# A change to a kernel

A Trainium2 kernel in Tile. Each change is traced through the code before it is run; then its result is given, and at the end why.

## The inputs

From the reference program:

~~~python
D_MODEL = 1024
BATCH = 1
SEQ = 1024
DEPTH = 1
GRID_W = 64
CTX_LEN = 256
H_A = 8
KV_A = 2
G_A = H_A // KV_A
DH_A = 64
WINDOW = 128
BLOCK = 128
BAND = BLOCK + 2 * WINDOW
H_B = 8
NOPE_B = 64
ROPE_B = 32
V_B = 64
Q_RANK = 384
KV_RANK = 256
MLA_SCALE = (NOPE_B + ROPE_B) ** -0.5
W_QA = H_A * DH_A
W_KA = KV_A * DH_A
W_VA = KV_A * DH_A
IN_WIDTHS = (W_QA, W_KA, W_VA, Q_RANK, KV_RANK, ROPE_B)
IN_DIM = sum(IN_WIDTHS)
SPLIT_POINTS = tuple(int(v) for v in np.cumsum(IN_WIDTHS)[:-1])
MIX_DIM = H_A * DH_A + H_B * V_B
N_EXPERTS = 16
CAP_FACTOR = 2
D_FF = 512
ROPE_BASE = 10000.0
EPS = 1e-6
kernel_name = "hybrid_swa_mla_ec_moe_dit"
_drawn_inputs = setup_inputs
def setup_inputs(seed: int = 0) -> dict:
    key = jax.random.key(seed)
    ks = jax.random.split(key, 20)
    f32 = jnp.float32
    L = DEPTH
    def nrm(k, shape, scale):
        return jax.random.normal(k, shape, f32) * scale
    return {
        "x": nrm(ks[0], (BATCH, SEQ, D_MODEL), 1.0),
        "c": nrm(ks[1], (BATCH, D_MODEL), 1.0),
        "ctx": nrm(ks[2], (BATCH, CTX_LEN, D_MODEL), 1.0),
        "c_ctx": nrm(ks[3], (D_MODEL,), 1.0),
        "w_mod": nrm(ks[4], (L, D_MODEL, 6 * D_MODEL), 0.5 * D_MODEL ** -0.5),
        "b_mod": nrm(ks[5], (L, 6 * D_MODEL), 0.01),
        "norm_attn": 1.0 + nrm(ks[6], (L, D_MODEL), 0.02),
        "norm_ffn": 1.0 + nrm(ks[7], (L, D_MODEL), 0.02),
        "w_in": nrm(ks[8], (L, D_MODEL, IN_DIM), D_MODEL ** -0.5),
        "sink": nrm(ks[9], (L, H_A), 0.5),
        "q_norm": 1.0 + nrm(ks[10], (L, Q_RANK), 0.02),
        "kv_norm": 1.0 + nrm(ks[11], (L, KV_RANK), 0.02),
        "w_q_up": nrm(ks[12], (L, Q_RANK, H_B * (NOPE_B + ROPE_B)), Q_RANK ** -0.5),
        "w_kv_up": nrm(ks[13], (L, KV_RANK, H_B * (NOPE_B + V_B)), KV_RANK ** -0.5),
        "w_out": nrm(ks[14], (L, MIX_DIM, D_MODEL), MIX_DIM ** -0.5),
        "w_router": nrm(ks[15], (L, D_MODEL, N_EXPERTS), D_MODEL ** -0.5),
        "w_gate": nrm(ks[16], (L, N_EXPERTS, D_MODEL, D_FF), D_MODEL ** -0.5),
        "w_up": nrm(ks[17], (L, N_EXPERTS, D_MODEL, D_FF), D_MODEL ** -0.5),
        "w_down": nrm(ks[18], (L, N_EXPERTS, D_FF, D_MODEL), D_FF ** -0.5),
        "norm_final": 1.0 + nrm(ks[19], (D_MODEL,), 0.02),
    }
def setup_inputs(seed=0):
    import zlib
    import numpy as np
    out = dict(_drawn_inputs(seed))
    spreads = {}
    factors = {'ctx': 3.433,
     'b_mod': 8.0,
     'norm_attn': 8.0,
     'norm_ffn': 8.0,
     'sink': 8.0,
     'q_norm': 8.0,
     'kv_norm': 8.0,
     'w_q_up': 3.516,
     'norm_final': 2.836}
    for name, (base, spread) in spreads.items():
        noise = np.random.default_rng([zlib.crc32(name.encode()), seed]).standard_normal(out[name].shape)
        drawn = base * np.exp(spread * noise) if base else spread * noise
        out[name] = __import__('jax').numpy.asarray(drawn.astype(out[name].dtype))
    for name, factor in factors.items():
        out[name] = (out[name] * factor).astype(out[name].dtype)
    return out
~~~

## The kernel

This version passes the check below. Parts that the changes do not touch are left out, as marked.

~~~python
from contextlib import ExitStack
import numpy as np
import concourse.bass as bass
import concourse.tile as tile
from concourse import mybir
from concourse._compat import with_exitstack
from concourse.masks import make_identity
F32 = mybir.dt.float32
F32R = mybir.dt.float32r
BF = mybir.dt.bfloat16
I32 = mybir.dt.int32
AF = mybir.ActivationFunctionType
OP = mybir.AluOpType
# ... lines 14 to 16 left out
D = 1024
S = 1024
CL = 256
NT = 8
NCT = 2
NK = NT + NCT
WIN = 1440
HA = 8
HB = 8
SC_A = 0.125
SC_B = 96 ** -0.5
NE = 16
CAP = 128
DFF = 512
EPS = 1e-6
NEG = -1e30
def f32(ap):
    return ap.bitcast(F32)
def row(src, off, n, parts):
    return bass.AP(tensor=src.tensor, offset=src.offset + off, ap=[[0, parts], [1, n]])
@with_exitstack
def tile_backbone(ctx: ExitStack, tc, x, c, ctxt, c_ctx, w_mod, b_mod, norm_attn, norm_ffn, w_in,
# ... lines 39 to 44 left out
    wmr = w_mod.rearrange("l d e -> (l d) e")
    winr = w_in.rearrange("l d e -> (l d) e")
    outr = out.rearrange("b s d -> (b s) d")
    class Pool:
        def __init__(self, name, side="left", space=None):
            kw = dict(name=name, bufs=1, side=side, reuse_waits="tile")
            if space is not None:
                kw["space"] = space
            self.g = tc.tile_pool(**kw)
            self.p = self.g.__enter__()
        def tile(self, shape, dt, name, bufs=1, tag=None):
            return self.p.tile(shape, dt, name=name, tag=tag or name, bufs=bufs)
        def close(self):
            self.g.__exit__(None, None, None)
# ... lines 59 to 62 left out
    def copy(eng, o, i, scale=None):
# ... lines 64 to 70 left out
    def split(hi_eng, lo_eng, hi, lo, src):
        copy(hi_eng, hi, src)
        lo_eng.tensor_sub(lo, src, f32(hi))
# ... lines 74 to 80 left out
    con = Pool("con")
    ident = con.tile([128, 128], F32, "ident")
    make_identity(nc, ident)
    identb = con.tile([128, 128], BF, "identb")
    dve.tensor_copy(identb, ident)
    vc = con.tile([128, 21], F32, "vc")
    cs = con.tile([128, 2, 8], F32, "cs")
# ... lines 88 to 92 left out
    sinkb = con.tile([128, HA], F32, "sinkb")
    nc.sync.dma_start(out=sinkb, in_=row(sink, 0, HA, 128))
    sink8 = con.tile([128, HA], F32, "sink8")
    ones = con.tile([128, 128], F32, "ones")
    dve.memset(ones, 1.0)
    neghalf = con.tile([128, 1], F32, "neghalf")
    pool.memset(neghalf, -0.5)
    def rstd_of(p, ss, n):
        r = p.tile([128, 1], F32, "rstd", bufs=4)
        pool.tensor_scalar(r, ss, 1.0 / n, EPS, op0=OP.mult, op1=OP.add)
        pool.tensor_tensor(out=r, in0=r, in1=neghalf, op=OP.pow)
        return r
    p1b = Pool("p1b")
# ... lines 106 to 115 stand in the diff
    mq = p1a.tile([128, 3, 128], F32, "mq")
    mlr = p1a.tile([128, 2, 128], BF, "mlr")
    ph1 = Pool("ph1")
    shb = ph1.tile([128, D], F32, "shb")
    scb = ph1.tile([128, D], F32, "scb")
    ph1b = Pool("ph1b")
    wmp = Pool("wmp", side="right")
    psa = Pool("psa", space=PSUM)
    def bank(tag, shape=(128, 512)):
        return psa.tile(list(shape), F32, tag, bufs={"s": 3, "x": 2, "m": 3}[tag])
    qaf = qa.rearrange("p t e -> p (t e)")
    brow, mr = qaf[0:1, 0:2 * D], qaf[0:4, 2 * D:4 * D]
    nc.sync.dma_start(out=brow, in_=row(b_mod, 0, 2 * D, 1))
    pst = bank("m", (128, 21))
    pe.transpose(pst, vr, ident[:21, :21])
    act.activation(vc, pst, AF.Copy)
    csv = cs.rearrange("p a k -> p (a k)")
    act.activation(csv, vc[:, 0:16], AF.Exp, scale=-1.0)
    dve.tensor_scalar(csv, csv, 1.0, None, op0=OP.add)
    dve.reciprocal(csv, csv)
    dve.tensor_mul(csv, csv, vc[:, 0:16])
# ... lines 137 to 154 left out
    for k in range(8):
        wmh = wmp.tile([128, 2 * D], F32R, "wmh", bufs=2)
        wml = wmp.tile([128, 2 * D], F32R, "wml", bufs=2)
        for q in range(2):
            wm = ph1b.tile([128, D], F32, "wm", bufs=4, tag="big")
# ... lines 160 to 204 left out
    def trans(t):
        h, hh, hl = hT[t]
        for b in range(2):
            pt = bank("m").rearrange("p (a b) -> p a b", a=4)
            for j in range(4):
                kk = 4 * b + j
                pe.transpose(pt[:, j], h[:, kk * 128:(kk + 1) * 128], ident)
            split(act, dve, hh[:, 4 * b:4 * b + 4], hl[:, 4 * b:4 * b + 4], pt)
    def rope(dst, src, tab, w, nh, eng):
        n = w // 4
        t1 = ph1b.tile([128, 512], F32, "rt1")[:, :nh * w]
        t2 = ph1b.tile([128, 512], F32, "rt2")[:, :nh * w]
        s3 = src
        v = lambda a: a.rearrange("p (h w) -> p h w", w=w)
        dve.tensor_mul(v(t1), s3, tab[:, None, 0:w].to_broadcast([128, nh, w]))
        v5 = lambda a: a.rearrange("p h (a c n) -> p h a c n", a=2, c=2)
        s5 = v5(s3)
        t5 = v5(v(t2))
        sn = tab[:, w:2 * w].rearrange("p (a c n) -> p a c n", a=2, c=2)
        for cc in range(2):
# ... lines 225 to 227 left out
    def proj(ts, hook=None):
        pss = []
        for t in ts:
            lat = t < NT
            groups = [(0, 512), (512, 512), (1024, 416)] if lat else [(512, 256), (1152, 288)]
            pss.append((groups, [bank(g) for g in (("s", "s", "s") if t % 2 == 0 else ("x", "x", "m"))[:len(groups)]]))
        for k in range(8):
            if hook is not None:
                hook(k)
            for t, (groups, ps) in zip(ts, pss):
                h, hh, hl = hT[t]
                for m, (st, mv) in enumerate(((hh, wih), (hh, wil), (hl, wih))):
                    for (o, n), p in zip(groups, ps):
                        pe.matmul(p[:, :n], st[:, k], mv[k][:, o:o + n], start=(k == 0 and m == 0),
                                  stop=(k == 7 and m == 2))
        return [ps for _, ps in pss]
    def evac(t, ps):
        lat = t < NT
        kt = t + NCT if lat else t - NT
        pk = ps[1] if lat else ps[0]
        pz = ps[2] if lat else ps[1]
        act.activation(va[:, kt], pk[:, 128:256], AF.Copy)
        junk = ph1b.tile([128, 512], F32, "rt1")
# ... lines 251 to 276 left out
        wst_[i] = ph1b.tile([128, D], F32, "wst", bufs=4, tag="big")[:, :HW]
# ... lines 278 to 286 left out
    def late_consts():
        pool.memset(mq, 0.0)
        pool.affine_select(out=mq[:, 0], in_=mq[:, 0], pattern=[[1, 128]], compare_op=OP.is_ge, fill=NEG,
                           base=0, channel_multiplier=-1)
        pool.affine_select(out=mq[:, 2], in_=mq[:, 2], pattern=[[-1, 128]], compare_op=OP.is_ge, fill=NEG,
                           base=0, channel_multiplier=1)
# ... lines 293 to 311 left out
    trans(1)
    def hook(k):
# ... lines 314 to 318 left out
        if k == 7:
            nc.sync.dma_start(out=ra, in_=rope_a)
            nc.sync.dma_start(out=rb, in_=rope_b)
            load_x(2)
            load_x(3)
    ps01 = proj((0, 1), hook)
    for o in (0, D):
        for n in range(2):
            pb = bank("m", (1, 512))
            pe.matmul(pb, sel[:, 1:2], mr[:, o + n * 512:o + (n + 1) * 512], start=True, stop=True)
            act.activation(mr[0:1, o + n * 512:o + (n + 1) * 512], pb, AF.Copy)
    nc.sync.dma_start(out=mrd, in_=mr[0:1, :])
    front(2)
    trans(2)
    evac(0, ps01[0])
# ... lines 334 to 344 stand in the diff
        evac(t, ps)
# ... lines 346 to 365 stand in the diff
            if a_row is not None:
                e8 = pl.tile([128, 8], F32, "e8", bufs=3)
# ... lines 368 to 383 stand in the diff
            self.u = 0
        def add(self, u, f):
            self.at.setdefault(u, []).append(f)
        def run(self, units, emit_s, emit_pv, la):
            n = len(units)
            st = {}
            for u in range(n + la):
                self.u = u
                for f in self.at.pop(u, []):
                    f()
                if u < n:
                    st[u] = emit_s(u, units[u])
                if u >= la:
                    emit_pv(u - la, units[u - la], st.pop(u - la))
            for u in sorted(self.at):
# ... lines 399 to 451 stand in the diff
        hs = (2 * pair, 2 * pair + 1)
        steps = []
# ... lines 454 to 464 stand in the diff
            for j in range(4):
                pe.transpose(pt[:, j * 128:(j + 1) * 128],
                             qa[:, 4 * b + j, pair * 128:(pair + 1) * 128], ident)
            sl = slice(b * 512, (b + 1) * 512)
            a, bb = hs
            act.activation(q2[a][0:64, sl], pt[0:64], AF.Copy)
            act.activation(q2[a][64:128, sl], pt[0:64], AF.Copy)
            dve.tensor_sub(ql[a][0:64, sl], pt[0:64], f32(q2[a][0:64, sl]))
            act.activation(q2[bb][64:128, sl], pt[64:128], AF.Copy)
            act.activation(q2[bb][0:64, sl], pt[64:128], AF.Copy)
            dve.tensor_sub(ql[bb][0:64, sl], pt[64:128], f32(q2[bb][64:128, sl]))
        steps += [lambda: tr(0), lambda: tr(1)]
        def mxc(h, t):
            pm = bank("m").rearrange("p (a b) -> p a b", a=2)
            for j in range(2):
                pe.matmul(pm[:, j], q2[h][0:64, (t + j) * 128:(t + j + 1) * 128], kst[g][0:64, 0:256],
                          start=True, stop=True)
            dve.tensor_reduce(out=mx[h][:, t:t + 2, 0], in_=pm, axis=AX.X, op=OP.max)
        def mxb(h, t):
            j0, j1 = max(t - 1, 0), min(t + 2, NT)
            n = (j1 - j0) * 128
# ... lines 486 to 492 stand in the diff
                                     scale=1.0, scalar=-3e38, op0=OP.add, op1=OP.max,
                                     accum_out=mx[h][:, t, 1:2])
        for h in hs:
            for t in range(0, NT, 2):
                steps.append(lambda h=h, t=t: (mxc(h, t), mxb(h, t)))
                steps.append(lambda h=h, t=t: mxb(h, t + 1))
        def fin():
            for i, h in enumerate(hs):
# ... lines 501 to 513 stand in the diff
        for hf in range(2):
            lst = [(0, 512 * hf, 512 * hf + 512, None)]
            for j in range(NT):
                b0, b1 = max(j - 1, 4 * hf), min(j + 1, 4 * hf + 3)
                if b0 <= b1:
                    lst.append((NCT + j, b0 * 128, (b1 + 1) * 128, j))
            lst.append((1, 512 * hf, 512 * hf + 512, None))
            for i, (kc, q0, q1, j) in enumerate(lst):
# ... lines 522 to 529 stand in the diff
        for i, f in enumerate(steps):
            R.add(base + 2 + i * (per_pair - 10) // len(steps), f)
    xo = {}
    OU = {}
    def s_a(u, un):
        h, hf, kc, q0, q1, j, first, last = un
        g = h // 4
        q2, ql = QA[h]
        n = q1 - q0
        ps = bank("s")
        ks = slice(kc * 128, (kc + 1) * 128)
        masks = []
        if j is not None:
            for m, b in ((0, j + 1), (1, j - 1)):
                if q0 <= b * 128 < q1:
                    masks.append((m, b * 128 - q0))
        pe.matmul(ps[:, :n], kst[g][:, ks], q2[:, q0:q1], start=True, stop=False)
        pe.matmul(ps[:, :n], k1t[g][:, ks], ql[:, q0:q1], start=False, stop=not masks)
        for i, (m, o) in enumerate(masks):
            pe.matmul(ps[:, o:o + 128], identb, mlr[:, m], start=False, stop=i == len(masks) - 1)
        pf, ph, lo = softmax_parts(pa, ps, n, SC_A)
        (dve if u % 2 else pool).tensor_sub(lo[:, :n], pf[:, :n], f32(ph[:, :n]))
        return ph, lo
    def pv_a(u, un, pp):
        h, hf, kc, q0, q1, j, first, last = un
        g = h // 4
        ph, lo = pp
        n = q1 - q0
        if first:
            xo[h, hf] = bank("x", (65, 512))
        xx = xo[h, hf]
        o = q0 - 512 * hf
        pe.matmul(xx[:, o:o + n], vah[:, kc, g, 0:65], ph[:, :n], start=first, stop=False)
        pe.matmul(xx[0:64, o:o + n], vah[:, kc, g, 66:130], ph[:, :n], start=False, stop=False)
# ... lines 564 to 578 stand in the diff
            pe.matmul(pb, ones[:, 0:1], macc[j][:, n * 512:(n + 1) * 512], start=True, stop=True)
            act.activation(macc[j][0:1, n * 512:(n + 1) * 512], pb, AF.Copy)
# ... lines 581 to 701 stand in the diff
            if h % 2 == 0:
# ... lines 703 to 709 stand in the diff
        def vprep():
            src = vb[:, :, h * 64:(h + 1) * 64]
# ... lines 712 to 721 stand in the diff
                pe.transpose(pt[:96, j * 128:(j + 1) * 128], qb[:, 4 * b + j, h * 96:(h + 1) * 96], ident)
            sl = slice(b * 512, (b + 1) * 512)
            act.activation(st["q"][0:96, sl], pt[:96], AF.Copy)
            dve.tensor_sub(st["l"][:, sl], pt[:96], f32(st["q"][0:96, sl]))
        def mxp(t, j):
            pm = bank("m")
            pe.matmul(pm, st["q"][0:96, t * 128:(t + 1) * 128], kh[0:96, j * 512:(j + 1) * 512],
                      start=True, stop=True)
            dve.tensor_reduce(out=st["m"][:, t, j:j + 1], in_=pm, axis=AX.X, op=OP.max)
        def mxq(t):
            pm = bank("m").rearrange("p (a b) -> p a b", a=2)
            for j in range(2):
                pe.matmul(pm[:, j], st["q"][0:96, (t + j) * 128:(t + j + 1) * 128], kh[0:96, 1024:1280],
# ... lines 735 to 746 stand in the diff
        for t in range(0, NT, 2):
            for tt in (t, t + 1):
# ... lines 749 to 767 stand in the diff
        qh, ql, kh, kl, vv = QB[h]
        ps = bank("s")
        ks = slice(kc * 128, (kc + 1) * 128)
        qs = slice(hf * 512, (hf + 1) * 512)
        pe.matmul(ps, kh[:, ks], qh[:, qs], start=True, stop=False)
        pe.matmul(ps, kh[0:96, ks], ql[:, qs], start=False, stop=False)
        pe.matmul(ps, kl[:, ks], qh[0:96, qs], start=False, stop=True)
        pf, ph, lo = softmax_parts(pbt, ps, 512, SC_B)
        (dve if u % 2 else pool).tensor_sub(lo, pf, f32(ph))
        return ph, lo
    def pv_b(u, un, pp):
        h, hf, kc, first, last = un
        ph, lo = pp
        vv = QB[h][4]
        if first:
            xo[h, hf] = bank("x", (65, 512))
        xx = xo[h, hf]
        pe.matmul(xx, vv[:, kc, 0:65], ph, start=first, stop=False)
        pe.matmul(xx[0:64], vv[:, kc, 66:130], ph, start=False, stop=False)
        pe.matmul(xx, vv[:, kc, 0:65], lo, start=False, stop=last)
        if last:
            if hf == 0:
# ... lines 790 to 804 stand in the diff
    affT = mod.tile([NE, S], F32, "affT")
    m8 = mod.tile([NE, 8], F32, "m8")
    po = Pool("po")
    wow = []
# ... lines 809 to 815 stand in the diff
    scf = po.tile([128, D], F32, "scf")
    nfb = po.tile([128, D], F32, "h2", bufs=2)
    for j, dst in enumerate((gab, shf, scf, gfb)):
        nc.sync.dma_start(out=dst, in_=modd[j:j + 1].to_broadcast([128, D]))
    nc.sync.dma_start(out=nfb, in_=row(norm_ffn, 0, D, 128))
    dve.scalar_tensor_tensor(scf, scf, 1.0, nfb, op0=OP.add, op1=OP.mult)
# ... lines 822 to 824 left out
    def load_mix(g):
# ... lines 826 to 829 left out
        for t in (2 * g, 2 * g + 1):
            xt = po.tile([128, D], F32, "xres", bufs=2)
            nc.sync.dma_start(out=xt, in_=xr[t * 128:(t + 1) * 128])
            xs.append(xt)
        mh = po.tile([128, 8, 256], F32R, "mixh", bufs=1)
        ml = po.tile([128, 8, 256], F32R, "mixl", bufs=1)
        for k in range(0, 8, 2):
            split(act, dve, mh[:, k:k + 2], ml[:, k:k + 2], m[:, k:k + 2])
# ... lines 838 to 843 left out
        sl = slice((t % 2) * 128, (t % 2) * 128 + 128)
# ... lines 845 to 868 left out
    def rout(t):
# ... lines 870 to 878 left out
        pr = pso.tile([128, NE], F32, "r", bufs=1)
        for k in range(8):
            pe.matmul(pr, th[:, k], wrf[:, k], start=(k == 0), stop=(k == 7))
        lg = po.tile([128, 2 * NE], F32, "lg", bufs=2)
        dve.tensor_copy(lg[:, 0:NE], pr)
        nm = po.tile([128, 2], F32, "nm", bufs=2)
        dve.tensor_reduce(out=nm[:, 0:1], in_=lg[:, 0:NE], axis=AX.X, op=OP.max)
        dve.tensor_scalar(nm[:, 0:1], nm[:, 0:1], -1.0, None, op0=OP.mult)
        act.activation(lg[:, NE:], lg[:, 0:NE], AF.Exp, bias=nm[:, 0:1], accum_out=nm[:, 1:2])
        dve.reciprocal(nm[:, 1:2], nm[:, 1:2])
        dve.tensor_scalar(aff[:, t], lg[:, NE:], nm[:, 1:2], None, op0=OP.mult)
        dve.tensor_copy(h2[:, D:], aff[:, t])
        nc.sync.dma_start(out=h2d[t * 128:(t + 1) * 128], in_=h2)
        pt = pso.tile([NE, 128], F32, "q", bufs=1)
        pe.transpose(pt, aff[:, t], ident)
# ... lines 894 to 900 left out
            load_mix((t + 1) // 2)
    rout(NT - 1)
    for i in range(CAP // 8):
        dve.max(out=m8, in_=affT)
# ... lines 905 to 911 stand in the diff
    pm = Pool("pm")
    pth = psx.tile([128, NE], F32, "t", bufs=2)
    pe.transpose(pth, m8[:, 7:8].to_broadcast([NE, 128]), ident[:NE, :NE])
    thr = pm.tile([128, NE], F32, "thr")
    dve.tensor_copy(thr, pth)
    ge = pm.tile([128, 2, NT, NE], BF, "ge")
    thb = thr[:, None, :].to_broadcast([128, NT, NE])
    dve.tensor_tensor(out=ge[:, 0], in0=aff, in1=thb, op=OP.is_gt)
    dve.tensor_tensor(out=ge[:, 1], in0=aff, in1=thb, op=OP.is_equal)
# ... lines 921 to 923 left out
    pool.affine_select(out=tri, in_=onesb, pattern=[[1, 128]], compare_op=OP.is_gt, fill=0.0, base=0,
# ... lines 925 to 927 left out
    for j in range(NT - 1):
        pe.matmul(pp[:, :, j + 1:], onesb, ge[:, :, j:j + 1].to_broadcast([128, 2, NT - 1 - j, NE]),
# ... lines 930 to 942 left out
    slot = pm.tile([128, CAP], F32, "slot")
    pool.iota(slot, pattern=[[1, CAP]], base=0, channel_multiplier=0, allow_small_or_imprecise_dtypes=True)
# ... lines 945 to 966 left out
    def tx(e):
# ... lines 968 to 970 left out
        for b in range(2):
            pt = psx.tile([128, 512], F32, "t", bufs=2)
            for j in range(4):
                kk = 4 * b + j
                pe.transpose(pt[:, j * 128:(j + 1) * 128], xg[:, kk * 128:(kk + 1) * 128], ident)
            pv = pt.rearrange("p (a b) -> p a b", a=4)
            split(act, dve, th[:, 4 * b:4 * b + 4], tl[:, 4 * b:4 * b + 4], pv)
# ... lines 978 to 985 left out
            seq += [(e - 1, 1, k) for k in range(4)]
    seq += [(NE - 1, 1, k) for k in range(4)]
    staged, W = {}, {}
    def w_load(i):
# ... lines 990 to 996 stand in the diff
            nc.sync.dma_start(out=s4[:, 1], in_=ur[e][:, k:k + 2])
            staged[i], staged[i + 1] = s4[:, :, 0], s4[:, :, 1]
        else:
            nc.sync.dma_start(out=st, in_=dr[e][:, k:k + 2])
            s4 = st.rearrange("p k (a f) -> p k a f", a=2)
            staged[i], staged[i + 1] = s4[:, 0], s4[:, 1]
    def w_split(i):
# ... lines 1004 to 1011 stand in the diff
    GU, HT, acc = {}, {}, {}
    def gu_step(i, e, k):
        th, tl = XT[e]
        if k == 0:
            acc[e] = (psx.tile([128, 512], F32, "a", bufs=2), psx.tile([128, 512], F32, "u", bufs=2))
        w = W.pop(i)
        for m, (a, b) in enumerate(((th, 0), (th, 1), (tl, 0))):
# ... lines 1019 to 1021 left out
        if k == 7:
            XT.pop(e)
            pa_, pu_ = acc.pop(e)
            sg = pm.tile([128, DFF], F32, "sg", bufs=1)
            act.activation(sg, pa_, AF.Silu)
            hh = pm.tile([128, DFF], F32, "hmid", bufs=2)
            dve.tensor_mul(hh, sg, pu_)
            GU[e] = hh
    def h_trans(e):
        hh = GU.pop(e)
        pt = psx.tile([128, 512], F32, "t", bufs=2)
        for j in range(4):
            pe.transpose(pt[:, j * 128:(j + 1) * 128], hh[:, j * 128:(j + 1) * 128], ident)
        th = pm.tile([128, 4, 128], F32R, "hth", bufs=2)
        tl = pm.tile([128, 4, 128], F32R, "htl", bufs=2)
        split(act, dve, th, tl, pt.rearrange("p (a b) -> p a b", a=4))
# ... lines 1038 to 1042 left out
        py = acc[e]
# ... lines 1044 to 1081 left out
    wmoe.close()
    pmf = Pool("pmf", side="right")
    for t in range(NT):
        a = pmf.tile([128, D], F32, "fin", bufs=8)
        nc.sync.dma_start(out=a, in_=accd[t * 128:(t + 1) * 128])
        ss = pmf.tile([128, 1], F32, "fss", bufs=4)
        junk = pmf.tile([128, D], F32, "fjunk", bufs=2)
        act.activation(junk, a, AF.Square, accum_out=ss)
        r = rstd_of(pmf, ss, D)
        dve.scalar_tensor_tensor(a, a, r, nfin, op0=OP.mult, op1=OP.mult)
        nc.scalar.dma_start(out=outr[t * 128:(t + 1) * 128], in_=a)
    pmf.close()
# ... lines 1094 to 1099 stand in the diff
def _rope_tables(half, nf):
    pos_all = np.arange(S)
    inv = (np.float32(10000.0) ** (-np.arange(nf, dtype=np.float32) / np.float32(nf))).astype(np.float32)
    cols, sins = [], []
    for pos in (pos_all // 64, pos_all % 64):
# ... lines 1105 to 1110 left out
_INS = ["x", "c", "ctx", "c_ctx", "w_mod", "b_mod", "norm_attn", "norm_ffn", "w_in", "sink", "q_norm",
        "kv_norm", "w_q_up", "w_kv_up", "w_out", "w_router", "w_gate", "w_up", "w_down", "norm_final"]
def kernel(**inputs):
# ... lines 1114 to 1117 left out
    def add(name, a):
        a = np.ascontiguousarray(a)
        arrays[f"in_{name}_dram"] = a
        args.append(nc.dram_tensor(f"in_{name}_dram", a.shape, mybir.dt.from_np(a.dtype),
                                   kind="ExternalInput").ap())
    for name in _INS:
        add(name, inputs[name])
    add("rope_a", _rope_tables(32, 16))
    add("rope_b", _rope_tables(16, 8))
    args.append(nc.dram_tensor("out_0_dram", (1, S, D), F32, kind="ExternalOutput").ap())
# ... lines 1128 to 1131 left out
~~~

## The check

Each version is built for the chip and then run in the instruction-level simulator with its race detector on. The run must end, and the outputs must be finite and agree with the reference within bounds. A version can fail by a data race, a semaphore race, a deadlock, NaN or inf, wrong values, a read of memory that it has not written, or a refusal by the build. The simulator fills memory that was never written with NaN and refuses most reads of bytes that still belong to an earlier tile. Tile gives a tile its slot at its first write; tiles of one tag take their slots in the order in which the code first writes them, while other ready work may be reordered; a deadlock over slots is found when the kernel is built.

## Change 1, to the kernel above

~~~diff
--- before.py
+++ after.py
@@ -106,10 +106,10 @@
     ckv = p1b.tile([128, NK, 256], F32, "ckv")
     kr = p1b.tile([128, NK, 32], F32, "kr")
     rb = p1b.tile([128, NT, 64], F32, "rb")
-    p1c = Pool("p1c")
+    p1a = Pool("p1a", side="right")
+    p1c = Pool("p1c", side="right")
     cq = p1c.tile([128, NT, 384], F32, "cq")
     ra = p1c.tile([128, NT, 128], F32, "ra")
-    p1a = Pool("p1a", side="right")
     qa = p1a.tile([128, NT, 512], F32, "qa")
     ka = p1a.tile([128, NK, 128], F32, "ka")
     va = p1a.tile([128, NK, 128], F32, "va")
@@ -334,11 +334,9 @@
     front(3)
     late_consts()
     for t in range(2, NK):
-        ps = proj((t,))[0]
+        ps = proj((t,), lambda k, t=t: trans(t + 1) if k == 5 and t + 1 < NK else None)[0]
         if t == 2:
             evac(1, ps01[1])
-        if t + 1 < NK:
-            trans(t + 1)
         if t + 2 < NK:
             load_x(t + 2)
             front(t + 2)
@@ -346,20 +344,22 @@
     phw.close()
     ph1b.close()
     ph1.close()
-    wst = Pool("wst")
-    wq = wst.tile([128, 3, 768], F32, "wq")
+    qbp = Pool("qbp")
+    qb = qbp.tile([128, NT, 768], F32, "qb")
+    pk = Pool("pk")
+    ph2 = Pool("ph2")
+    wq = ph2.tile([128, 3, 768], F32, "wq")
     nc.sync.dma_start(out=wq, in_=w_q_up.rearrange("l (k p) e -> p (l k) e", p=128))
-    wkv = wst.tile([128, 2, 1024], F32, "wkv")
-    nc.sync.dma_start(out=wkv, in_=w_kv_up.rearrange("l (k p) e -> p (l k) e", p=128))
     def finish_steps(pl, h, ou, a_row):
         st = {}
+        hh = h if a_row is not None else HA + h
         def s0():
             l8 = pl.tile([128, 8], F32, "l8", bufs=3)
-            nc.sync.dma_start(out=l8, in_=ou[64:65, :])
+            nc.scalar.dma_start(out=l8, in_=ou[64:65, :])
             st["l"] = l8
             if a_row is not None:
                 n8 = pl.tile([128, 8], F32, "n8", bufs=3)
-                nc.sync.dma_start(out=n8, in_=f32(a_row))
+                nc.scalar.dma_start(out=n8, in_=f32(a_row))
                 st["n"] = n8
         def s1():
             l8 = st["l"]
@@ -368,16 +368,14 @@
                 act.activation(e8, st["n"], AF.Exp, scale=SC_A, bias=sinkb[:, h:h + 1])
                 dve.tensor_add(l8, l8, e8)
             dve.reciprocal(l8, l8)
-            hh = h if a_row is not None else HA + h
             nc.sync.dma_start(out=rcd[hh:hh + 1].rearrange("a (p j) -> (a p) j", j=8), in_=l8)
-            r = pl.tile([64, S], F32, "rbc", bufs=2)
+            r = pl.tile([64, S], F32, "rbc", bufs=1)
             nc.sync.dma_start(out=r, in_=rcd[hh:hh + 1].to_broadcast([64, S]))
             st["r"] = r
         def s2():
-            hh = h if a_row is not None else HA + h
             pool.tensor_mul(ou[0:64], ou[0:64], st["r"])
             nc.sync.dma_start(out=mixd[hh * 64:(hh + 1) * 64, :], in_=ou[0:64])
-        return [s0, s1, s2]
+        return list(zip((1, 6, 13), (s0, s1, s2)))
     class Runner:
         def __init__(self):
             self.at = {}
@@ -399,53 +397,34 @@
                 for f in self.at[u]:
                     f()
             self.at = {}
+    PB = [3, 5]
     def softmax_parts(pl, ps, n, scale):
-        pf = pl.tile([128, 512], F32, "pf", bufs=2)
-        ph = pl.tile([128, 512], F32R, "ph", bufs=4)
-        lo = pl.tile([128, 512], F32R, "pl", bufs=4)
+        pf = pl.tile([128, 512], F32, "pf", bufs=PB[0])
+        ph = pl.tile([128, 512], F32R, "ph", bufs=PB[1])
+        lo = pl.tile([128, 512], F32R, "pl", bufs=PB[1])
         act.activation(ph[:, :n], ps[:, :n], AF.Exp, scale=scale)
         act.activation(pf[:, :n], ps[:, :n], AF.Exp, scale=scale)
         return pf, ph, lo
-    mac = Pool("mac")
-    macc = [mac.tile([128, D], F32, f"macc{j}") for j in range(4)]
-    for j in range(4):
-        pool.memset(macc[j], 0.0)
-        nc.sync.dma_start(out=macc[j][0:1, :], in_=row(b_mod, (2 + j) * D, D, 1))
-    pend = []
-    def mod_acc():
-        k, j, wm = pend.pop(0)
-        dve.scalar_tensor_tensor(macc[j], wm, cs[:, 0, k:k + 1], macc[j], op0=OP.mult, op1=OP.add)
-    def mod_step(k, j):
-        wm = mac.tile([128, D], F32, "wm2", bufs=2)
-        nc.sync.dma_start(out=wm, in_=wmr[k * 128:(k + 1) * 128, (2 + j) * D:(3 + j) * D])
-        pend.append((k, j, wm))
-        if len(pend) > 1:
-            mod_acc()
-    pa = Pool("pa")
-    kst, k1t = [], []
-    for g in range(2):
-        kst.append(pa.tile([128, NK * 128], F32R, f"ks{g}"))
-        k1t.append(pa.tile([65, NK * 128], F32R, f"k1{g}"))
-        dve.tensor_copy(k1t[g][64:65, :], ones[0:1, 0:1].to_broadcast([1, NK * 128]))
-    vah = pa.tile([128, NK, 2, 130], F32R, "vah")
+    kst = [pk.tile([128, NK * 128], F32R, f"ks{g}") for g in range(2)]
+    k1t = [pk.tile([65, NK * 128], F32R, f"k1{g}") for g in range(2)]
+    vah = pk.tile([128, NK, 2, 130], F32R, "vah")
     vas = va.rearrange("p t (g d) -> p t g d", g=2)
-    dve.tensor_copy(vah[:, :, :, 64], ones[:, 0:2 * NK].rearrange("p (a b) -> p a b", b=2))
-    for t in range(0, NK, 5):
-        dve.tensor_copy(vah[:, t:t + 5, :, 0:64], vas[:, t:t + 5])
-        pool.tensor_sub(vah[:, t:t + 5, :, 66:130], vas[:, t:t + 5], f32(vah[:, t:t + 5, :, 0:64]))
-    for t0, t1 in ((0, 4), (4, 8), (8, 10)):
+    def va_prep(t0, t1):
+        dve.tensor_copy(vah[:, t0:t1, :, 0:64], vas[:, t0:t1])
+        pool.tensor_sub(vah[:, t0:t1, :, 66:130], vas[:, t0:t1], f32(vah[:, t0:t1, :, 0:64]))
+    def ka_prep(t0, t1):
         n = (t1 - t0) * 128
-        pt = bank("s")
+        pt = bank("m")
         for t in range(t0, t1):
             pe.transpose(pt[:, (t - t0) * 128:(t - t0 + 1) * 128], ka[:, t], ident)
         sl = slice(t0 * 128, t1 * 128)
         act.activation(kst[0][0:64, sl], pt[0:64, :n], AF.Copy)
-        act.activation(k1t[0][0:64, sl], pt[0:64, :n], AF.Copy)
         dve.tensor_sub(kst[0][64:128, sl], pt[0:64, :n], f32(kst[0][0:64, sl]))
-        act.activation(kst[1][0:64, sl], pt[64:128, :n], AF.Copy)
-        act.activation(k1t[1][0:64, sl], pt[64:128, :n], AF.Copy)
         act.activation(kst[1][64:128, sl], pt[64:128, :n], AF.Copy)
+        dve.tensor_copy(kst[1][0:64, sl], f32(kst[1][64:128, sl]))
         dve.tensor_sub(kst[1][64:128, sl], pt[64:128, :n], f32(kst[1][64:128, sl]))
+        for g in range(2):
+            pool.tensor_copy(k1t[g][0:64, sl], f32(kst[g][0:64, sl]))
     QA = {}
     def prep_a(pair):
         g = pair // 2
@@ -454,11 +433,11 @@
         q2, ql, mx, nm = {}, {}, {}, {}
         def alloc():
             for h in hs:
-                q2[h] = pa.tile([128, S], F32R, "q2", bufs=4)
-                ql[h] = pa.tile([65, S], F32R, "ql", bufs=4)
+                q2[h] = pk.tile([128, S], F32R, "q2", bufs=4)
+                ql[h] = pk.tile([65, S], F32R, "ql", bufs=4)
                 QA[h] = (q2[h], ql[h])
-                mx[h] = pa.tile([128, 8, 2], F32, "mx", bufs=4)
-            nm["v"] = pa.tile([128, 16], F32, "nm", bufs=2)
+                mx[h] = pk.tile([128, 8, 2], F32, "mx", bufs=4)
+            nm["v"] = pk.tile([128, 16], F32, "nm", bufs=2)
         steps.append(alloc)
         def tr(b):
             pt = bank("m")
@@ -486,7 +465,7 @@
             pm = bank("m")
             pe.matmul(pm[:, :n], q2[h][0:64, t * 128:(t + 1) * 128],
                       kst[g][0:64, (NCT + j0) * 128:(NCT + j1) * 128], start=True, stop=True)
-            junk = pa.tile([128, 384], F32, "mjunk")
+            junk = pk.tile([128, 384], F32, "mjunk")
             mo = j0 - (t - 1)
             dve.tensor_tensor_reduce(out=junk[:, :n], in0=pm[:, :n],
                                      in1=mq[:, mo:mo + (j1 - j0)].rearrange("p a b -> p (a b)"),
@@ -501,13 +480,14 @@
                 v = nm["v"][:, 8 * i:8 * i + 8]
                 dve.tensor_max(v, mx[h][:, :, 0], mx[h][:, :, 1])
                 dve.tensor_scalar(v, v, sink8[:, h:h + 1], -1.0, op0=OP.max, op1=OP.mult)
+        def fin2():
             pt = bank("m")
             pe.transpose(pt[:16, :128], nm["v"], ident)
-            rr = pa.tile([16, 128], F32R, "rr", bufs=2)
+            rr = pk.tile([16, 128], F32R, "rr", bufs=2)
             act.activation(rr, pt[:16, :128], AF.Copy)
             for i, h in enumerate(hs):
                 pool.dma_start(out=ql[h][64:65, :], in_=rr[8 * i:8 * i + 8, :])
-        steps.append(fin)
+        steps += [fin, lambda: None, fin2]
         return steps
     units = []
     for h in range(HA):
@@ -522,8 +502,79 @@
                 units.append((h, hf, kc, q0, q1, j, i == 0, i == len(lst) - 1))
     R = Runner()
     per_pair = len(units) // 4
-    for f in prep_a(0):
+    wqh = ph2.tile([128, 3, 768], F32R, "wqh")
+    wql = ph2.tile([128, 3, 768], F32R, "wql")
+    cqh = ph2.tile([128, 3, S], F32R, "cqh")
+    cql = ph2.tile([128, 3, S], F32R, "cql")
+    def wq_split(k):
+        split(act, pool, wqh[:, k], wql[:, k], wq[:, k])
+    def cq_trans(b, k):
+        pt = bank("x")
+        for j in range(4):
+            pe.transpose(pt[:, j * 128:(j + 1) * 128], cq[:, 4 * b + j, k * 128:(k + 1) * 128], ident)
+        sl = slice(512 * b, 512 * b + 512)
+        act.activation(cqh[:, k, sl], pt, AF.Copy, scale=vc[:, 16 + k:17 + k])
+        dve.scalar_tensor_tensor(cql[:, k, sl], pt, vc[:, 16 + k:17 + k], f32(cqh[:, k, sl]),
+                                 op0=OP.mult, op1=OP.subtract)
+    def q_up(t, g):
+        pq = bank("s")
+        for k in range(3):
+            for m, (st, mv) in enumerate(((cqh, wqh), (cqh, wql), (cql, wqh))):
+                pe.matmul(pq[:, :384], st[:, k, t * 128:(t + 1) * 128], mv[:, k, g * 384:(g + 1) * 384],
+                          start=(k == 0 and m == 0), stop=(k == 2 and m == 2))
+        s3 = pq[:, :384].rearrange("p (h w) -> p h w", w=96)
+        d3 = qb[:, t, g * 384:(g + 1) * 384].rearrange("p (h w) -> p h w", w=96)
+        act.activation(d3[:, :, 0:64], s3[:, :, 0:64], AF.Copy)
+        t1 = ph2.tile([128, 4, 32], F32, "t1", bufs=2)
+        t2 = ph2.tile([128, 4, 32], F32, "t2", bufs=2)
+        dve.tensor_mul(t1, s3[:, :, 64:96], rb[:, t, None, 0:32].to_broadcast([128, 4, 32]))
+        v5 = lambda a: a.rearrange("p h (a c n) -> p h a c n", a=2, c=2)
+        sn = rb[:, t, 32:64].rearrange("p (a c n) -> p a c n", a=2, c=2)
+        for cc in range(2):
+            dve.tensor_mul(v5(t2)[:, :, :, cc], v5(s3[:, :, 64:96])[:, :, :, 1 - cc],
+                           sn[:, None, :, cc].to_broadcast([128, 4, 2, 8]))
+        pool.tensor_add(d3[:, :, 64:96], t1, t2)
+    for k in range(3):
+        wq_split(k)
+    ka_prep(0, 4)
+    ka_prep(4, 8)
+    ka_prep(8, 10)
+    for g in range(2):
+        dve.tensor_copy(k1t[g][64:65, :], ones[0:1, 0:1].to_broadcast([1, NK * 128]))
+    sa = prep_a(0)
+    for f in sa[:3]:
         f()
+    sa = sa[3:]
+    for k in range(3):
+        cq_trans(0, k)
+    fill = [lambda b=1, k=k: cq_trans(b, k) for k in range(3)]
+    fill = [lambda t=t, g=g: q_up(t, g) for t in range(4) for g in range(2)] + fill
+    fill += [lambda t=t, g=g: q_up(t, g) for t in range(4, 8) for g in range(2)]
+    fill.append(lambda: dve.tensor_copy(vah[:, :, :, 64], ones[:, 0:2 * NK].rearrange("p (a b) -> p a b", b=2)))
+    fill += [lambda t=t: va_prep(t, t + 5) for t in (0, 5)]
+    while sa or fill:
+        if fill:
+            fill.pop(0)()
+        if sa:
+            sa.pop(0)()
+    ph2.close()
+    p1c.close()
+    mac = Pool("mac")
+    macc = [mac.tile([128, D], F32, f"macc{j}") for j in range(4)]
+    for j in range(4):
+        pool.memset(macc[j], 0.0)
+        nc.sync.dma_start(out=macc[j][0:1, :], in_=row(b_mod, (2 + j) * D, D, 1))
+    pend = []
+    def mod_acc():
+        k, j, wm = pend.pop(0)
+        dve.scalar_tensor_tensor(macc[j], wm, cs[:, 0, k:k + 1], macc[j], op0=OP.mult, op1=OP.add)
+    def mod_step(k, j):
+        wm = mac.tile([128, D], F32, "wm2", bufs=2)
+        nc.sync.dma_start(out=wm, in_=wmr[k * 128:(k + 1) * 128, (2 + j) * D:(3 + j) * D])
+        pend.append((k, j, wm))
+        if len(pend) > 1:
+            mod_acc()
+    pa = Pool("pa")
     for pr in range(1, 4):
         steps = prep_a(pr)
         base = (pr - 1) * per_pair
@@ -564,15 +615,15 @@
         pe.matmul(xx[:, o:o + n], vah[:, kc, g, 0:65], lo[:, :n], start=False, stop=last)
         if last:
             if hf == 0:
-                OU[h] = pa.tile([65, S], F32, "ou", bufs=3)
+                OU[h] = pa.tile([65, S], F32, "ou", bufs=2)
             act.activation(OU[h][:, 512 * hf:512 * hf + 512], xx, AF.Copy)
             if hf == 1:
-                for d, f in zip((1, 5, 10), finish_steps(pa, h, OU[h], QA[h][1][64:65, :])):
+                for d, f in (finish_steps(pa, h, OU[h], QA[h][1][64:65, :])):
                     R.add(R.u + d, f)
     for i in range(32):
         R.add(2 + i * 2, lambda i=i: mod_step(i // 4, i % 4))
     R.add(2 + 64, mod_acc)
-    R.run(units, s_a, pv_a, 3)
+    R.run(units, s_a, pv_a, 4)
     for j in range(4):
         for n in range(2):
             pb = bank("m", (1, 512))
@@ -581,121 +632,82 @@
         nc.sync.dma_start(out=modd[j:j + 1, :], in_=macc[j][0:1, :])
     pa.close()
     mac.close()
+    pk.close()
     p1a.close()
+    wms = Pool("wms", side="right")
     pbk = Pool("pbk", side="right")
-    qb = pbk.tile([128, NT, 768], F32, "qb")
     kn = pbk.tile([128, 4, NK * 128], F32, "kn")
     vb = pbk.tile([128, NK, 512], F32, "vb")
-    ph2 = Pool("ph2")
-    wqh = ph2.tile([128, 3, 768], F32R, "wqh")
-    wql = ph2.tile([128, 3, 768], F32R, "wql")
-    for k in range(3):
-        split(act, pool, wqh[:, k], wql[:, k], wq[:, k])
-    cqh = ph2.tile([128, 3, S], F32R, "cqh")
-    cql = ph2.tile([128, 3, S], F32R, "cql")
-    i = 0
-    for b in range(2):
-        for k in range(3):
-            pt = bank("m")
-            i += 1
-            for j in range(4):
-                pe.transpose(pt[:, j * 128:(j + 1) * 128], cq[:, 4 * b + j, k * 128:(k + 1) * 128], ident)
-            sl = slice(512 * b, 512 * b + 512)
-            act.activation(cqh[:, k, sl], pt, AF.Copy, scale=vc[:, 16 + k:17 + k])
-            dve.scalar_tensor_tensor(cql[:, k, sl], pt, vc[:, 16 + k:17 + k], f32(cqh[:, k, sl]),
-                                     op0=OP.mult, op1=OP.subtract)
-    for t in range(NT):
-        pq = [bank("s") for _ in range(2)]
-        for k in range(3):
-            for m, (st, mv) in enumerate(((cqh, wqh), (cqh, wql), (cql, wqh))):
-                for g in range(2):
-                    pe.matmul(pq[g][:, :384], st[:, k, t * 128:(t + 1) * 128], mv[:, k, g * 384:(g + 1) * 384],
-                              start=(k == 0 and m == 0), stop=(k == 2 and m == 2))
-        for g in range(2):
-            s3 = pq[g][:, :384].rearrange("p (h w) -> p h w", w=96)
-            d3 = qb[:, t, g * 384:(g + 1) * 384].rearrange("p (h w) -> p h w", w=96)
-            act.activation(d3[:, :, 0:64], s3[:, :, 0:64], AF.Copy)
-            t1 = ph2.tile([128, 4, 32], F32, "t1", bufs=2)
-            t2 = ph2.tile([128, 4, 32], F32, "t2", bufs=2)
-            dve.tensor_mul(t1, s3[:, :, 64:96], rb[:, t, None, 0:32].to_broadcast([128, 4, 32]))
-            v5 = lambda a: a.rearrange("p h (a c n) -> p h a c n", a=2, c=2)
-            sn = rb[:, t, 32:64].rearrange("p (a c n) -> p a c n", a=2, c=2)
-            for cc in range(2):
-                dve.tensor_mul(v5(t2)[:, :, :, cc], v5(s3[:, :, 64:96])[:, :, :, 1 - cc],
-                               sn[:, None, :, cc].to_broadcast([128, 4, 2, 8]))
-            pool.tensor_add(d3[:, :, 64:96], t1, t2)
-    ph2.close()
-    pbk2 = Pool("pbk2", side="right")
-    khs = [pbk2.tile([97, NK * 128], F32R, f"kh{i}") for i in range(3)]
-    kls = [pbk2.tile([96, NK * 128], F32R, f"kl{i}") for i in range(3)]
+    khs = [pbk.tile([97, NK * 128], F32R, f"kh{i}") for i in range(2)]
+    kls = [pbk.tile([96, NK * 128], F32R, f"kl{i}") for i in range(2)]
+    pbq = Pool("pbq", side="right")
     ph2 = Pool("ph2b")
+    wkv = ph2.tile([128, 2, 1024], F32, "wkv")
+    nc.sync.dma_start(out=wkv, in_=w_kv_up.rearrange("l (k p) e -> p (l k) e", p=128))
     cvh = ph2.tile([128, 2, NK * 128], F32R, "cvh")
     cvl = ph2.tile([128, 2, NK * 128], F32R, "cvl")
+    krh = ph2.tile([32, NK * 128], F32R, "krh")
+    krl = ph2.tile([32, NK * 128], F32R, "krl")
     wkh = ph2.tile([128, 2, 512], F32R, "wkh")
     wkl = ph2.tile([128, 2, 512], F32R, "wkl")
     wvh = ph2.tile([128, 2, 512], F32R, "wvh")
     wvl = ph2.tile([128, 2, 512], F32R, "wvl")
-    for k in range(2):
-        w4 = wkv[:, k].rearrange("p (h a d) -> p h a d", a=2, d=64)
-        v3 = lambda a: a.rearrange("p (h d) -> p h d", d=64)
-        split(act, dve, v3(wkh[:, k]), v3(wkl[:, k]), w4[:, :, 0])
-        split(act, dve, v3(wvh[:, k]), v3(wvl[:, k]), w4[:, :, 1])
-    for t0, t1 in ((0, 4), (4, 8), (8, 10)):
-        n = (t1 - t0) * 128
-        sl = slice(t0 * 128, t1 * 128)
-        for k in range(2):
-            pt = bank("m")
-            i += 1
-            for t in range(t0, t1):
-                pe.transpose(pt[:, (t - t0) * 128:(t - t0 + 1) * 128], ckv[:, t, k * 128:(k + 1) * 128], ident)
-            act.activation(cvh[:, k, sl], pt[:, :n], AF.Copy, scale=vc[:, 19 + k:20 + k])
-            dve.scalar_tensor_tensor(cvl[:, k, sl], pt[:, :n], vc[:, 19 + k:20 + k], f32(cvh[:, k, sl]),
-                                     op0=OP.mult, op1=OP.subtract)
-    krh = ph2.tile([32, NK * 128], F32R, "krh")
-    krl = ph2.tile([32, NK * 128], F32R, "krl")
-    for t0, t1 in ((0, 4), (4, 8), (8, 10)):
+    TG = ((0, 4), (4, 8), (8, 10))
+    def ckv_trans(t0, t1, k):
         n = (t1 - t0) * 128
         sl = slice(t0 * 128, t1 * 128)
         pt = bank("m")
-        i += 1
+        for t in range(t0, t1):
+            pe.transpose(pt[:, (t - t0) * 128:(t - t0 + 1) * 128], ckv[:, t, k * 128:(k + 1) * 128], ident)
+        act.activation(cvh[:, k, sl], pt[:, :n], AF.Copy, scale=vc[:, 19 + k:20 + k])
+        dve.scalar_tensor_tensor(cvl[:, k, sl], pt[:, :n], vc[:, 19 + k:20 + k], f32(cvh[:, k, sl]),
+                                 op0=OP.mult, op1=OP.subtract)
+    def kr_trans(t0, t1):
+        n = (t1 - t0) * 128
+        sl = slice(t0 * 128, t1 * 128)
+        pt = bank("s")
         for t in range(t0, t1):
             pe.transpose(pt[:32, (t - t0) * 128:(t - t0 + 1) * 128], kr[:, t], ident)
         split(act, dve, krh[:, sl], krl[:, sl], pt[:32, :n])
-    for q in range(3):
+    def kr_copy(q):
         dve.tensor_copy(khs[q][64:96, :], f32(krh))
         dve.tensor_copy(kls[q][64:96, :], f32(krl))
         dve.tensor_copy(khs[q][96:97, :], ones[0:1, 0:1].to_broadcast([1, NK * 128]))
-    for pr in range(4):
-        for t0, t1 in ((0, 4), (4, 8), (8, 10)):
-            n = (t1 - t0) * 128
-            sl = slice(t0 * 128, t1 * 128)
-            pt = bank("s")
-            for k in range(2):
-                for m, (st, mv) in enumerate(((wkh, cvh), (wkl, cvh), (wkh, cvl))):
-                    pe.matmul(pt[:, :n], st[:, k, pr * 128:(pr + 1) * 128], mv[:, k, sl],
-                              start=(k == 0 and m == 0), stop=(k == 1 and m == 2))
-            act.activation(kn[:, pr, sl], pt[:, :n], AF.Copy)
-    for t in range(NK):
+    def kn_mm(pr, t0, t1):
+        n = (t1 - t0) * 128
+        sl = slice(t0 * 128, t1 * 128)
         pt = bank("s")
+        for k in range(2):
+            for m, (st, mv) in enumerate(((wkh, cvh), (wkl, cvh), (wkh, cvl))):
+                pe.matmul(pt[:, :n], st[:, k, pr * 128:(pr + 1) * 128], mv[:, k, sl],
+                          start=(k == 0 and m == 0), stop=(k == 1 and m == 2))
+        act.activation(kn[:, pr, sl], pt[:, :n], AF.Copy)
+    def v_mm(t):
+        pt = bank("x")
         for k in range(2):
             for m, (st, mv) in enumerate(((cvh, wvh), (cvh, wvl), (cvl, wvh))):
                 pe.matmul(pt, st[:, k, t * 128:(t + 1) * 128], mv[:, k], start=(k == 0 and m == 0),
                           stop=(k == 1 and m == 2))
         (act.copy if t % 2 else dve.tensor_copy)(vb[:, t], pt)
-    ph2.close()
-    wst.close()
-    p1c.close()
-    p1b.close()
-    pwo = Pool("pwo")
-    wof = pwo.tile([128, 8, D], F32, "wof")
-    pbt = Pool("pbt")
-    vh = [pbt.tile([128, NK, 130], F32R, f"vh{i}") for i in range(2)]
+    for t0, t1 in TG:
+        kr_trans(t0, t1)
+        for k in range(2):
+            ckv_trans(t0, t1, k)
+    for k in range(2):
+        w4 = wkv[:, k].rearrange("p (h a d) -> p h a d", a=2, d=64)
+        v3 = lambda a: a.rearrange("p (h d) -> p h d", d=64)
+        split(act, dve, v3(wkh[:, k]), v3(wkl[:, k]), w4[:, :, 0])
+        split(act, pool, v3(wvh[:, k]), v3(wvl[:, k]), w4[:, :, 1])
+    for t0, t1 in TG:
+        kn_mm(0, t0, t1)
+    kr_copy(0)
+    vh = [pbq.tile([128, NK, 130], F32R, f"vh{i}") for i in range(2)]
     for i in range(2):
         dve.tensor_copy(vh[i][:, :, 64], ones[:, 0:NK])
     QB = {}
     def prep_b(h):
         st = {}
-        kh, kl, vv = khs[h % 3], kls[h % 3], vh[h % 2]
+        kh, kl, vv = khs[h % 2], kls[h % 2], vh[h % 2]
         steps = []
         def kprep():
             src = kn[:, h // 2]
@@ -703,7 +715,7 @@
                 act.activation(kh[0:64, :], src[0:64], AF.Copy)
                 pool.tensor_sub(kl[0:64, :], src[0:64], f32(kh[0:64, :]))
             else:
-                scr = pbt.tile([128, NK * 128], F32R, "scr")
+                scr = pbq.tile([128, NK * 128], F32R, "scr")
                 act.activation(kh[0:64, :], src[64:128], AF.Copy)
                 dve.tensor_copy(scr[64:128], src[64:128])
                 pool.tensor_sub(kl[0:64, :], src[64:128], f32(scr[64:128]))
@@ -712,10 +724,10 @@
             dve.tensor_copy(vv[:, :, 0:64], src)
             pool.tensor_sub(vv[:, :, 66:130], src, f32(vv[:, :, 0:64]))
         def alloc():
-            st["q"] = pbt.tile([97, S], F32R, "qh", bufs=2)
-            st["l"] = pbt.tile([96, S], F32R, "ql", bufs=2)
+            st["q"] = pbq.tile([97, S], F32R, "qh", bufs=2)
+            st["l"] = pbq.tile([96, S], F32R, "ql", bufs=2)
             QB[h] = (st["q"], st["l"], kh, kl, vv)
-            st["m"] = pbt.tile([128, 8, 3], F32, "mx", bufs=2)
+            st["m"] = pbq.tile([128, 8, 3], F32, "mx", bufs=2)
         def tr(b):
             pt = bank("m")
             for j in range(4):
@@ -735,12 +747,15 @@
                           start=True, stop=True)
             dve.tensor_reduce(out=st["m"][:, t:t + 2, 2], in_=pm, axis=AX.X, op=OP.max)
         def fin():
-            nm = pbt.tile([128, 8], F32, "nm", bufs=2)
+            nm = pbq.tile([128, 8], F32, "nm", bufs=2)
             dve.tensor_reduce(out=nm, in_=st["m"], axis=AX.X, op=OP.max)
             dve.tensor_scalar(nm, nm, -1.0, None, op0=OP.mult)
+            st["nm"] = nm
+        def fin2():
+            nm = st["nm"]
             pt = bank("m")
             pe.transpose(pt[:8, :128], nm, ident)
-            rr = pbt.tile([8, 128], F32R, "rr", bufs=2)
+            rr = pbq.tile([8, 128], F32R, "rr", bufs=2)
             act.activation(rr, pt[:8, :128], AF.Copy)
             pool.dma_start(out=st["q"][96:97, :], in_=rr)
         steps += [kprep, alloc, lambda: tr(0), lambda: tr(1), vprep]
@@ -749,19 +764,44 @@
                 for j in range(2):
                     steps.append(lambda t=tt, j=j: mxp(t, j))
             steps.append(lambda t=t: mxq(t))
-        steps.append(fin)
+        steps += [fin, lambda: None, fin2]
         return steps
     units = [(h, hf, kc, kc == 0, kc == NK - 1) for h in range(HB) for hf in range(2) for kc in range(NK)]
     per = 2 * NK
-    for f in prep_b(0):
+    sb = prep_b(0)
+    fill = [lambda t=t: v_mm(t) for t in range(NK)]
+    fill += [lambda pr=pr, g=g: kn_mm(pr, *g) for pr in range(1, 4) for g in TG]
+    fill += [lambda q=q: kr_copy(q) for q in (1,)]
+    vp = sb.pop(4)
+    for f in sb[:4]:
         f()
+        fill.pop(0)()
+    sb = sb[4:]
+    while sb or fill:
+        if fill:
+            fill.pop(0)()
+        if sb:
+            sb.pop(0)()
+    vp()
+    ph2.close()
+    pbt = Pool("pbt")
+    PB[:] = [2, 4]
     for h in range(1, HB):
         steps = prep_b(h)
         for i, f in enumerate(steps):
             R.add((h - 1) * per + 2 + i * (per - 6) // len(steps), f)
+    wof = {}
+    slots = []
+    def stage():
+        n = len(slots)
+        slots.append(n)
+        n %= 7
+        return (wms if n < 2 else wms2).tile([128, 2, D], F32, f"wst{n}")
     def load_wo(k):
-        nc.sync.dma_start(out=wof[:, k:k + 2], in_=w_out.rearrange("l (k p) e -> p (l k) e", p=128)[:, k:k + 2])
-    for k in range(0, 8, 2):
+        w = stage()
+        nc.sync.dma_start(out=w, in_=w_out.rearrange("l (k p) e -> p (l k) e", p=128)[:, k:k + 2])
+        wof[k], wof[k + 1] = w[:, 0], w[:, 1]
+    for k in range(0, 4, 2):
         R.add(40 + 5 * k, lambda k=k: load_wo(k))
     def s_b(u, un):
         h, hf, kc, first, last = un
@@ -790,15 +830,19 @@
                 OU[h] = pbt.tile([65, S], F32, "ou", bufs=2)
             act.activation(OU[h][:, 512 * hf:512 * hf + 512], xx, AF.Copy)
             if hf == 1:
-                for d, f in zip((1, 5, 10), finish_steps(pbt, h, OU[h], None)):
+                for d, f in (finish_steps(pbt, h, OU[h], None)):
                     R.add(R.u + d, f)
     R.run(units, s_b, pv_b, 3)
     pbt.close()
-    pbk2.close()
+    pbq.close()
     pbk.close()
     psa.close()
     pso = Pool("pso", space=PSUM)
-    wms = Pool("wms", side="right")
+    qbp.close()
+    p1b.close()
+    wms2 = Pool("wms2", side="right")
+    load_wo(4)
+    load_wo(6)
     mod = Pool("mod", side="right")
     gfb = mod.tile([128, D], F32, "gfb")
     aff = mod.tile([128, NT, NE], F32, "aff")
@@ -809,7 +853,7 @@
     for k in range(8):
         a = po.tile([128, D], F32R, f"woh{k}")
         b = po.tile([128, D], F32R, f"wol{k}")
-        split(act, dve, a, b, wof[:, k])
+        split(act, dve, a, b, wof[k])
         wow.append((a, b))
     gab = po.tile([128, D], F32, "gab")
     shf = po.tile([128, D], F32, "shf")
@@ -905,7 +949,6 @@
         if i < CAP // 8 - 1:
             dve.match_replace(out=affT, in_to_replace=m8, in_values=affT, imm_value=-1.0)
     po.close()
-    pwo.close()
     pso.close()
     psx = Pool("psx", space=PSUM)
     wmoe = Pool("wmoe", side="right")
@@ -990,7 +1033,7 @@
         if i >= len(seq) or seq[i][2] % 2:
             return
         e, kind, k = seq[i]
-        st = wms.tile([128, 2, 1024], F32, "wst", bufs=4)
+        st = stage()
         if kind == 0:
             s4 = st.rearrange("p a (k f) -> p a k f", k=2)
             nc.sync.dma_start(out=s4[:, 0], in_=gr[e][:, k:k + 2])
@@ -1004,8 +1047,8 @@
         if i >= len(seq):
             return
         src = staged.pop(i)
-        hi = wmoe.tile([128, 2, 512], F32R, "wh", bufs=10)
-        lo = wmoe.tile([128, 2, 512], F32R, "wl", bufs=10)
+        hi = wmoe.tile([128, 2, 512], F32R, "wh", bufs=8)
+        lo = wmoe.tile([128, 2, 512], F32R, "wl", bufs=8)
         act.activation(hi, src, AF.Copy)
         (pool if i % 3 == 2 else dve).tensor_sub(lo, src, f32(hi))
         W[i] = (hi, lo)
@@ -1094,6 +1137,7 @@
     pm.close()
     psx.close()
     mod.close()
+    wms2.close()
     wms.close()
     con.close()
     dram.close()
~~~

### Trace

**Step 1. The hunks, in order.**
- `p1a` opens before `p1c`, both on the right; `cq` and `ra` change side.
- `trans(t + 1)` moves into `proj` at k == 5 (tag "m").
- `wst` goes; `qbp`, `pk`, `ph2` open on the left; `wkv` loads later.
- `finish_steps`: two DMAs move to the scalar queue, `rbc` drops to one buffer, delays become 1, 6, 13.
- `softmax_parts` takes its bufs from `PB`: 3/5, later 2/4.
- `ka_prep`, `va_prep` rebuild `kst`, `k1t`, `vah`; `fin` is split into `fin`, an empty step and `fin2`.
- The q up-projection moves ahead of attention A (tags "x", "s").
- `ou` bufs 2, lookahead 4.
- Attention B: `khs`/`kls` 3 to 2, `pbq`, `v_mm` on "x", filler interleaving.
- `stage()` gives seven slots over `wms` and `wms2`; `wh`/`wl` go from 10 to 8.

**Step 2. Pool stacks.** Right side: `p1a`, `p1c`, then earlier right pools that close before the attention code (`wmp`'s closing line is left out). `p1c.close()` precedes `p1a.close()`. Then come `wms`, `pbk`, `pbq`, closed as `pbq`, `pbk`, with `wms2`, `mod`, `wmoe` above `wms`. Left: `p1b`, `qbp`, `pk`, `ph2`; then `mac`, `pa`; closes run pa, mac, pk. Later `ph2b`, `pbt`, then `qbp`, `p1b`. Every close is a top of stack.

**Step 3. Space, prep of A (bytes per partition).** `p1b` 10240+1280+2048 = 13568. `p1a` 16384+5120+5120+1536+512 = 28672. `p1c` 16384. `qbp` 24576. `pk`: 10240+10240+10400+16384+16384+256+128+1536+1024 = 66592. `ph2`: 3×9216+2×12288+2048 = 54272. The sum is 204064, plus roughly 1.6 KB of printed `con`, so about 205.7 KB against about 208 KiB. It fits by about 7 KB.

**Step 4. Space, later.** A running: 13568+28672+24576+66592+24576 (`mac`)+about 39200 (`pa`) = 197184 plus `con`. B prep: 13568+24576+16384 (`wms`)+61440 (`pbk`)+33184 (`pbq`)+55296 (`ph2b`) = 204448 plus `con`, about 206 KB; nearly 7 KB remain. `pbt` (about 33 KB) replaces `ph2b`. In the `po` phase staging plus `pwo` was 65536 and is now 57344. In the MoE phase 32768+81920 becomes 57344+65536, a growth of 8192; `pm` is partly left out, so no total can be formed there.

**Step 5. The moved `trans`.** Does it starve tag "m" (3 banks)? At t = 2, `ps01[1]` still holds one "m" until `evac(1, ps01[1])`; `trans(3)` takes the other two, and the splits free them. For odd t the third group holds one "m" first written at k = 0, leaving two again. The data is there: `front(3)` ran before the loop and `front(t + 2)` runs after `proj` in each trip with t + 2 < NK. At t = 9 the lambda does nothing. `hh`/`hl` need tiles t and t+1 live, as `proj((0, 1), hook)` already did.

**Step 6. `ka_prep`.** `kst[1][64:128, sl]` first gets the rounded value, is copied to `kst[1][0:64, sl]`, then is overwritten by `pt - f32(itself)`. In code order the copy reads before the overwrite, and Tile orders it. `kst[1]` thus has hi above lo, as before. The `pool.tensor_copy` into `k1t` reads SBUF only, so GpSimd's lack of a PSUM port does not matter. Row 64 is written by the ones copy before any `s_a`.

**Step 7. Fillers of A.** `cq_trans(0, k)` runs for all k before `q_up(0..3)`; the three `cq_trans(1, k)` stand before `q_up(4..7)`. `k` and `b` are bound as defaults. `sa[:3]` is alloc, tr(0), tr(1), needing `qa` only; the maxima need `kst`, built above. Columns 0:65 and 66:130 of `vah` are written before the run; column 65 is never read. Each `q_up` opens one accumulation group in its own bank.

**Step 8. Lookahead 4.** `s_a(u)` comes before `pv_a(u - 4)`: five live `ph`/`lo`, bufs 5. B has lookahead 3 with 4. `pf` is freed by its subtraction, not by pv. Units: 7+7 per head, 28 per pair. With 22 prep steps the last lands at base + 2 + 21·18//22 = base + 19, before the pair starts at base + 28.

**Step 9. Could the ACT-queue `n8` DMA deadlock against `ql`?** `tr(0)` at base + 2 writes `ql[bb]` into the slot of the pair before last. That pair's last pv is emitted at base + 3, and its `s0` reads row 64 at base + 4. So the DVE write waits for an instruction emitted later. By hand: ACT reaches `l8` after the `OU` copy, which needs pv(base − 1), whose `lo` was emitted at base − 1, ahead of the blocked write. Exps up to base + 3 need `pf(base)` freed; base is even, so that subtraction is on GpSimd. `s_a(base + 3)` needs the "s" bank of unit base, freed by its exps. PE blocks at the fourth "m", in `mxb` at base + 4, after pv(base − 1). So `n8` issues and frees the slot even under strict per-engine order.

**Step 10. `rbc` and `ou`.** Heads finish 14 units apart. `s2` of head h is at +13, `s1` of head h+1 at +20, so one `rbc` suffices. `OU[h+2]` is first written at about +21, after that `s2`. DRAM order write-then-read through `rcd` remains tracked by Tile.

**Step 11. Two key buffers in B.** `prep_b(h)` writes `khs[h % 2]` at (h−1)·20 + 2; head h−2's last `s_b` is emitted at (h−1)·20 − 1. `vprep`, step 4 of 28, lands at +4; head h−2's last pv is at +2. The order is right. The last step is at +2 + 27·14//28 = +15, before 20. Rows 64:97 survive because `kprep` writes only 0:64; `kr_copy(0)` runs early and `kr_copy(1)` ends `fill`. `vp()` follows all ten `v_mm`.

**Step 12. Staging.** `load_wo(0)` and `(2)` take n = 0, 1 in `wms`; `(4)` and `(6)` take 2, 3 after `wms2` exists. MoE goes on at 4, 5, 6, then 7 % 7 = 0. Slot 0's old tile was read by the `wof` splits, emitted earlier. Eight `wh` slots must carry the split lookahead, whose lines are left out; a split waiting for an earlier matmul on another engine is not by itself a cycle.

**Step 13. Weighing.** No fault found. The riskiest new access is the `ql`/`n8` reuse, closed by the `OU` copy depending only on work emitted ahead of the blocked subtraction; for `khs` it is `base`-style spacing of 20 units. Remaining doubt: MoE space and lookahead. A pass is expected.

Verdict before the run: it passes the check (chance of passing: 80 in 100).

### Result

The version deadlocked.

~~~text
DeadlockException: Deadlock detected!
Tile m_2833 (needed by I-2834, InstMatmult from kernel.py::466) is waiting for a slot of tag 'm' (without tag= or offset=, a tile's tag is its name) of pool 'psa' (bufs=3); all of that tag's slots are held by m_2773, m_2803, m_2829.
Tile ql_2770 (needed by I-2783, InstTensorTensor from kernel.py::454) is waiting for a slot of tag 'ql' (without tag= or offset=, a tile's tag is its name) of pool 'pk' (bufs=4); all of that tag's slots are held by ql_1723, ql_2213, ql_2216, ql_2767.
Tile wm2_2837 (needed by I-2838, InstDMACopy from kernel.py::573) is waiting for a slot of tag 'wm2' (without tag= or offset=, a tile's tag is its name) of pool 'mac' (bufs=2); all of that tag's slots are held by wm2_2738, wm2_2784.
If the tiles on a line above must be live at the same time, raise bufs= for their tag or give some of them another tag.
  line 1172, in kernel: with tile.TileContext(nc) as tc:
~~~

## Trying a fix

ql_2770 is head 5's, needed by `tr(0)`'s last subtraction at unit 30; ql_1723 is head 1's, whose last reader is the `n8` DMA. Lookahead 4 emits pv 27 at unit 31 and `s0` at 32. `tr(1)` at 31 comes first: in its PSUM bank, Tile serializes the ACT copies behind DVE's first subtraction, and DVE stands at `tr(0)`. ACT therefore reaches neither the `OU` copy nor `n8`. m_2773 and m_2803 are the two `tr` banks, m_2829 is `mxc`'s; m_2833 is `mxb`'s. wm2_2837 waits for `mod_acc` on the same DVE. Step 9 missed the ACT stop. The repair must emit `s0` before `ql` is rewritten: starting preparation at base + 5 needs no space and keeps lookahead 4; attention B has no such late reader.

~~~diff
--- before.py
+++ after.py
@@ -580,5 +580,5 @@
         base = (pr - 1) * per_pair
         for i, f in enumerate(steps):
-            R.add(base + 2 + i * (per_pair - 10) // len(steps), f)
+            R.add(base + 5 + i * (per_pair - 10) // len(steps), f)
     xo = {}
     OU = {}
~~~

For pairs 2 and 3, `s0` stands at base + 4 and `tr(0)` at base + 5, so the `ql` wait names a reader already emitted. The 22 steps end at base + 22, six units before use, and no space total changes. Attention B's `kh`, `vh`, `qh` and `ou` reuses are likewise emitted in order. What remains is the unprinted MoE lookahead against eight `wh` slots, which the first fault may have hidden. Chance of passing: 80 in 100.

The patched version passed the check.

The run confirms that starting preparation three units later cures the fault for the check; the patched version was not run on a chip. It does not prove how ACT was held, since no run tested that alone. "Tile serializes the ACT copies behind DVE's first subtraction" is true of the two `q2[bb]` copies of `tr(1)`, not the two `q2[a]` copies before it. "The repair must emit `s0` before `ql` is rewritten" is stricter than the rule: the kernel before the change writes `ql` ahead of `s0` and passes. The patch gives up three units of slack before each pair.

## Why change 1 failed

The rule that decides is Tile's: a tile gets its slot at its first write, and a slot is free only after every access to the tile that held it. A wait of that kind is safe in code order when the last reader is emitted first.

Before the change, the `ql` write already stood ahead of that reader. Three things protected it, as the code reads. Lookahead 3 emitted the `OU` copy at unit 30, ahead of `tr(1)`. `s0` followed at 31, ahead of the next `mod_step` and of the first `mxc` at 32. Its `n8` DMA went out on the sync queue, where no copy of `tr(1)` stood before it.

The change put the `OU` copy behind `tr(1)` and `n8` on the scalar queue behind both. That the stalled copies of `tr(1)` held them back rests on Tile's ordering of two engines within one PSUM bank. The patch removes the late reader whichever link closed the cycle.

On a chip. The build stops while the instructions are being ordered, so no program exists and nothing reaches a chip.

The trace in hindsight. Step 9 reached the right pair of lines and failed in closing it. It saw that the `ql[bb]` write "waits for an instruction emitted later". It then concluded "So `n8` issues and frees the slot even under strict per-engine order". Its walk of ACT looked at the exps and at the `OU` copy's own inputs, and left out the copies of `tr(1)`, which are emitted at base + 3 ahead of the `OU` copy and share a PSUM bank with a subtraction on the blocked engine.

It also did not list the callbacks of unit base + 4 in order. `R.add` appends, and `s0` is added during the run, so it follows `mxb` and `mod_step`. No step followed the claims on the two `wm2` buffers; step 4 counts them only as space in `mac`.

Step 8 checked lookahead 4 against `ph`, `lo` and `pf` only. Comparing units would have shown `s0` moving from 31 to 32. The counts of 28 units, 22 steps and base + 19 are correct for that version; in the patched version the last step lands at base + 22. Step 13's closing of the `ql` risk falls with step 9.

To carry over. When a lookahead or delay grows, or a reader moves to another queue, recompute the unit at which the old tile's last reader is emitted against the first write that reuses its slot. If the reader comes later, treat the reuse as a deadlock unless it is shown to pass every blocked instruction, DMAs and copies that share a PSUM bank with a blocked engine included.
